# A change to a kernel

A Trainium2 kernel in raw Bass. Each change is traced through the code before it is run; then its result is given, and at the end why.

## The inputs

From the reference program:

~~~python
D_MODEL = 1024
BATCH = 1
SEQ = 512
DEPTH = 1
CHUNK = 64
MIX_WIDTH = D_MODEL
HG_WIDTH = MIX_WIDTH // 2
CONV_WIDTH = MIX_WIDTH - HG_WIDTH
HG_EXPAND = 128
HG_HEADS = HG_WIDTH // HG_EXPAND
HG_DK = HG_EXPAND
HG_DV = HG_WIDTH // HG_HEADS
CONV_K = 3
N_MEM = 256
XA_HEADS = 4
XA_HEAD_DIM = D_MODEL // XA_HEADS
D_FF = ((8 * D_MODEL // 3 + 255) // 256) * 256
IN_COLS = 4 * HG_WIDTH + 3 * CONV_WIDTH
EPS = 1e-6
kernel_name = "hymba_hgrn2_shortconv_macaron_block"
_drawn_inputs = setup_inputs
def setup_inputs(seed: int = 0) -> dict:
    key = jax.random.key(seed)
    ks = iter(jax.random.split(key, 32))
    def nrm(shape, scale):
        return jax.random.normal(next(ks), shape, jnp.float32) * scale
    def gain(shape):
        return 1.0 + nrm(shape, 0.02)
    L = DEPTH
    return {
        "x": nrm((BATCH, SEQ, D_MODEL), 1.0),
        "mem": nrm((BATCH, N_MEM, D_MODEL), 1.0),
        "ffn1_norm": gain((L, D_MODEL)),
        "ffn1_w_gu": nrm((L, D_MODEL, 2 * D_FF), D_MODEL ** -0.5),
        "ffn1_w_down": nrm((L, D_FF, D_MODEL), D_FF ** -0.5),
        "mix_norm": gain((L, D_MODEL)),
        "w_in": nrm((L, D_MODEL, IN_COLS), D_MODEL ** -0.5),
        "lb_logits": nrm((DEPTH + 1, HG_WIDTH), 0.5),
        "hg_norm": gain((L, HG_DV)),
        "conv_w": nrm((L, CONV_K, CONV_WIDTH), CONV_K ** -0.5),
        "conv_norm": gain((L, CONV_WIDTH)),
        "w_out": nrm((L, MIX_WIDTH, D_MODEL), MIX_WIDTH ** -0.5),
        "xa_norm": gain((L, D_MODEL)),
        "mem_norm": gain((L, D_MODEL)),
        "xa_wq": nrm((L, D_MODEL, D_MODEL), D_MODEL ** -0.5),
        "xa_wkv": nrm((L, D_MODEL, 2 * D_MODEL), D_MODEL ** -0.5),
        "xa_wo": nrm((L, D_MODEL, D_MODEL), D_MODEL ** -0.5),
        "ffn2_norm": gain((L, D_MODEL)),
        "ffn2_w_gu": nrm((L, D_MODEL, 2 * D_FF), D_MODEL ** -0.5),
        "ffn2_w_down": nrm((L, D_FF, D_MODEL), D_FF ** -0.5),
        "final_norm": gain((D_MODEL,)),
    }
def setup_inputs(seed=0):
    import zlib
    import numpy as np
    out = dict(_drawn_inputs(seed))
    spreads = {}
    factors = {'ffn1_norm': 5.079,
     'lb_logits': 3.118,
     'hg_norm': 8.0,
     'conv_norm': 4.782,
     'xa_norm': 8.0,
     'mem_norm': 8.0,
     'ffn2_norm': 8.0,
     'final_norm': 2.952}
    for name, (base, spread) in spreads.items():
        noise = np.random.default_rng([zlib.crc32(name.encode()), seed]).standard_normal(out[name].shape)
        drawn = base * np.exp(spread * noise) if base else spread * noise
        out[name] = __import__('jax').numpy.asarray(drawn.astype(out[name].dtype))
    for name, factor in factors.items():
        out[name] = (out[name] * factor).astype(out[name].dtype)
    return out
~~~

## The kernel

This version passes the check below. Parts that the changes do not touch are left out, as marked.

~~~python
import concourse.bass as bass
from concourse import mybir
from contextlib import ExitStack
D = 1024
T = 512
KC = D // 128
FF = 2816
FC = FF // 128
HEADS = 4
CC = 4
M = 256
XH = 4
CHUNK = 64
NCH = T // CHUNK
TT = T // 128
EPS = 1e-6
HALVES = [slice(0, T // 2), slice(T // 2, T)]
SLOTS = 4
UNIT = 1024
DOWN_SPLIT = [8, 8, 6]
LEVELS = [32, 16, 8, 4, 2, 1]
NL = len(LEVELS) + 1
MASK_COLS = 64 * len(LEVELS) + 128
U_FFN1 = 0
N_UP = 2 * FC
N_DOWN = KC * len(DOWN_SPLIT)
U_DOWN1 = U_FFN1 + N_UP
U_MIX = U_DOWN1 + N_DOWN
MIX_SLOTS = [("f", 0), ("q", 0), ("v", 0), ("v", 1), ("v", 2), ("v", 3),
# ... lines 30 to 32 left out
U_WOUT = U_MIX + len(MIX_SLOTS)
U_KT = U_WOUT + KC
XA_ORDER = [("q", 0), ("q", 1), ("vx", 0), ("S", 0), ("vx", 1), ("q", 2), ("T", 0), ("q", 3), ("O", 0),
            ("q", 4), ("S", 1), ("q", 5), ("q", 6), ("T", 1), ("S", 2), ("O", 1), ("q", 7), ("T", 2), ("S", 3), ("O", 2)]
XU = {}
# ... lines 38 to 42 left out
U_WO = _u
U_FFN2 = U_WO + KC
U_DOWN2 = U_FFN2 + N_UP
NU = U_DOWN2 + N_DOWN
PARAMS = {}
# ... lines 48 to 52 left out
NPAR = _at
HEAD_START = [1, 7, 12, 17]
HEAD_STEPS = [("A", 0), ("L", 0), ("L", 1), ("L", 2), ("K", 0), ("Q", 0), ("S", 0), ("O", 0), ("N", 0)]
STEPS = [[(kind, h, a) for h in range(HEADS) for r, (kind, a) in enumerate(HEAD_STEPS) if HEAD_START[h] + r == at]
# ... lines 57 to 59 left out
def block_kernel(nc, w_all, x_t, mem_t, params, consts_mask, ident_d, out):
# ... lines 61 to 63 left out
    ALU = mybir.AluOpType
    ACT = mybir.ActivationFunctionType
    AX = mybir.AxisListType
    MULT, ADD, SUB = ALU.mult, ALU.add, ALU.subtract
    ctx = ExitStack()
    with ctx:
        def sb(name, shape, dt=f32, where=ctx):
            return where.enter_context(nc.sbuf_tensor(name, shape, dt))
        def sem(name):
            return ctx.enter_context(nc.semaphore(name))
        raw = sb("raw", [128, SLOTS, UNIT])
        wh = sb("wh", [128, SLOTS, UNIT], f32r)
        wl = sb("wl", [128, SLOTS, UNIT], f32r)
        x = sb("x", [128, KC, T])
        xh = sb("xh", [128, KC, T], f32r)
        xl = sb("xl", [128, KC, T], f32r)
# ... lines 80 to 86 left out
        ones = sb("ones", [128, 128])
        ident = sb("ident", [128, 128])
        masks = sb("masks", [128, MASK_COLS], u8)
        par = sb("par", [128, NPAR])
# ... lines 91 to 104 left out
        V = sb("V", [128, TT, 512], f32, mix_mem)
        b = sb("b", [128, T], f32, mix_mem)
        restart = sb("restart", [128, T], f32, mix_mem)
        X = sb("X", [128, 2, T], f32, mix_mem)
# ... lines 109 to 112 left out
        S = sb("S", [128, NCH - 1, 128], f32, mix_mem)
# ... lines 114 to 135 left out
        P = ubuf[:, :, :].rearrange("p a t -> p (a t)").rearrange("p (t m) -> p t m", m=M)
        xa_mem.close()
        bank = [ctx.enter_context(nc.psum_tensor(f"bank{i}", [128, 512], f32)) for i in range(4)]
        score_bank = [ctx.enter_context(nc.psum_tensor(f"score{i}", [128, 512], f32)) for i in range(2)]
        o_bank = ctx.enter_context(nc.psum_tensor("o_bank", [128, 512], f32))
        n_bank = ctx.enter_context(nc.psum_tensor("n_bank", [128, 512], f32))
        raw_loaded = [sem(f"raw_loaded{i}") for i in range(SLOTS)]
        x_loaded = [sem(f"x_loaded{i}") for i in range(KC)]
        par_loaded = sem("par_loaded")
        mask_loaded = sem("mask_loaded")
        ident_loaded = sem("ident_loaded")
        mem_loaded = sem("mem_loaded")
        out_stored = sem("out_stored")
        half_done = sem("half_done")
        x_half = sem("x_half")
        sq_half = sem("sq_half")
        hi_ready = sem("hi_ready")
        lo_ready = sem("lo_ready")
        unit_used = sem("unit_used")
        group_read = sem("group_read")
        x_hi = sem("x_hi")
        x_lo = sem("x_lo")
# ... lines 158 to 207 left out
        def pcol(name, i):
            return par[:, PARAMS[name] + i:PARAMS[name] + i + 1]
        DIFFS = len(LEVELS) + 1
        EXPS = DIFFS + 1
        FN = {s_: i for i, s_ in enumerate([s_ for s_ in MIX_SLOTS if s_[0] in "qfg"])}
        SN = {s_: i for i, s_ in enumerate([s_ for s_ in MIX_SLOTS if s_[0] in "qg"])}
        G_UP1 = 0
        G_DOWN1 = G_UP1 + N_UP
        G_MIX = G_DOWN1 + KC
# ... lines 217 to 226 left out
        G_V = SLOT_GROUP[MIX_SLOTS.index(("v", 0))]
        G_WOUT = g
        G_KT = G_WOUT + KC
# ... lines 230 to 234 left out
        G_WO = g
        G_UP2 = G_WO + KC
        G_DOWN2 = G_UP2 + N_UP
        X_GROUP = [None, G_DOWN1, G_WOUT, G_WO, G_DOWN2]
        Q_X0, Q_X1, Q_CONV, Q_X2, Q_X3, Q_X4 = 0, 8, 16, 20, 28, 36
# ... lines 240 to 245 left out
        N = {n: i for i, n in enumerate(n_uses)}
        roots = [n for n in n_uses if isinstance(n, str) or n[0] == "N"]
        R = {n: i for i, n in enumerate(roots)}
        def score_no(h, a):
            return NL * h + a
        block = ctx.enter_context(nc.Block())
        @block.sync
        def _(sp):
            sp.dma_start(raw[:, 0, :], w_all[0, :, :]).then_inc(raw_loaded[0], 16)
            sp.dma_start(par[:, :], params).then_inc(par_loaded, 16)
            for m in range(KC):
                sp.dma_start(x[:, m, :], x_t[m, :, :]).then_inc(x_loaded[m], 16)
            for u in range(1, SLOTS):
                sp.dma_start(raw[:, u, :], w_all[u, :, :]).then_inc(raw_loaded[u], 16)
            sp.dma_start(gbuf[:, :, :].rearrange("p a t -> p (a t)")[:, 0:MASK_COLS], consts_mask)\
              .then_inc(mask_loaded, 16)
            sp.dma_start(ident[:, :], ident_d).then_inc(ident_loaded, 16)
            with sp.Fori(1, NU // SLOTS) as i:
                for c in range(SLOTS):
                    sp.wait_ge(lo_ready, i * SLOTS + (c - SLOTS + 1))
                    sp.dma_start(raw[:, c, :], w_all[bass.ds(i * SLOTS + c, 1), :, :].rearrange("a p n -> p (a n)"))\
                      .then_inc(raw_loaded[c], 16)
            for h in range(2):
                for m in range(0, KC, 2):
                    sp.wait_ge(cat_new, KC + KC * h + m + 2)
                    sp.dma_start(out[m:m + 2, :, HALVES[h]].rearrange("a p t -> p a t"), x[:, m:m + 2, HALVES[h]])\
                      .then_inc(out_stored, 16)
            sp.wait_ge(out_stored, 16 * KC)
        @block.gpsimd
        def _(pool):
            with pool.Fori(0, NU // SLOTS) as i:
                for c in range(SLOTS):
                    pool.wait_ge(hi_ready, i * SLOTS + (c + 1))
                    nc.gpsimd.tensor_tensor(wl[:, c, :], raw[:, c, :], wh[:, c, :].bitcast(f32), SUB)\
                        .then_inc(lo_ready, 1)
        @block.scalar
        def _(act):
            def hi(u):
                slot = u % SLOTS
                act.wait_ge(raw_loaded[slot], (u // SLOTS + 1) * 16)
                if u >= SLOTS:
                    act.wait_ge(unit_used, u + 1 - SLOTS)
                nc.scalar.activation(wh[:, slot, :], raw[:, slot, :], ACT.Copy).then_inc(hi_ready, 1)
            def ahead(u):
                if u + SLOTS < NU:
                    hi(u + SLOTS)
            def ahead_loop(first, i4, c):
                u = first + c + SLOTS
                slot = u % SLOTS
                act.wait_ge(raw_loaded[slot], i4 * (16 // SLOTS) + 16 * (u // SLOTS + 1))
                act.wait_ge(unit_used, i4 + (u + 1 - SLOTS))
                nc.scalar.activation(wh[:, slot, :], raw[:, slot, :], ACT.Copy).then_inc(hi_ready, 1)
            def square(src, n):
                if n >= 2:
                    act.wait_ge(sq_added, n - 1)
                nc.scalar.activation(sq[:, n % 2, :], src, ACT.Square).then_inc(sq_ready, 1)
            def new_x(phase, m, qn, split=True, i=None):
                xs = x[:, m, :] if i is None else x[:, bass.ds(i * 4 + m, 1), :].rearrange("p a t -> p (a t)")
                if i is None:
                    act.wait_ge(group_read, X_GROUP[phase] + m + 5)
                if split:
                    name = ["ffn1", "mix", "xa", "ffn2"][phase]
                    if i is None:
                        dst, gcol = xh[:, m, :], pcol(name, m)
                    else:
                        dst = xh[:, bass.ds(i * 4 + m, 1), :].rearrange("p a t -> p (a t)")
                        gcol = par[:, bass.ds(i * 4 + (gain[name] + m), 1)]
                    nc.scalar.activation(dst, xs, ACT.Copy, scale=gcol).then_inc(x_hi, 1)
                if i is None and qn + m >= 2:
                    act.wait_ge(sq_added, qn + m - 1)
                nc.scalar.activation(sq[:, (qn + m) % 2, :], xs, ACT.Square).then_inc(sq_ready, 1)
            own = [0]
            def link(ins):
                own[0] += 1
                ins.then_inc(act_step, 1)
                act.wait_ge(act_step, own[0])
            def inverse_root(name, dst, src, width):
                act.preload_act_table_set("natural_log_exp_and_others")
                act.wait_ge(n_done, N[name] + 1)
                link(nc.scalar.activation(dst, src, ACT.Ln, bias=eps, scale=1.0 / width))
                nc.scalar.activation(dst, dst, ACT.Exp, scale=-0.5).then_inc(rms_ready, 1)
            def ffn(norm, which):
                u0, g0, hb = (U_FFN1, G_UP1, 0) if which == 0 else (U_FFN2, G_UP2, FC)
                def up(i, j):
                    ahead_loop(u0, i * 4, 2 * j)
                    act.wait_ge(group_read, i * 4 + (g0 + 2 * j + 5))
                    nc.scalar.activation(gbuf[:, j, :], gbuf[:, j, :], ACT.Silu).then_inc(silu_ready, 1)
                    act.wait_ge(hid_new, i * 2 + (hb + j + 1))
                    ahead_loop(u0, i * 4, 2 * j + 1)
                    nc.scalar.activation(hid_h[:, bass.ds(i * (2 * T) + j * T, T)], ubuf[:, j, :], ACT.Copy)\
                        .then_inc(hid_hi, 1)
                for j in range(2):
                    if j == 0:
                        ahead(u0)
                        inverse_root(norm, rstd[:, :], n_bank[:, :], D)
                        act.wait_ge(group_read, g0 + 2 * j + 5)
                        nc.scalar.activation(gbuf[:, j, :], gbuf[:, j, :], ACT.Silu).then_inc(silu_ready, 1)
                        ahead(u0 + 1)
                    else:
                        ahead(u0 + 2)
                        act.wait_ge(group_read, g0 + 2 * j + 5)
                        nc.scalar.activation(gbuf[:, j, :], gbuf[:, j, :], ACT.Silu).then_inc(silu_ready, 1)
                        ahead(u0 + 3)
                    act.wait_ge(hid_new, hb + j + 1)
                    nc.scalar.activation(hid_h[:, j * T:(j + 1) * T], ubuf[:, j, :], ACT.Copy).then_inc(hid_hi, 1)
                with act.Fori(1, FC // 2) as i:
                    up(i, 0)
                    up(i, 1)
                ud = u0 + N_UP
                nd = len(DOWN_SPLIT)
                phase = 1 if which == 0 else 4
                qn = Q_X1 if which == 0 else Q_X4
                if which == 0:
                    with act.Fori(0, KC // 4) as i:
                        for m in range(4):
                            for c in range(nd):
                                if c == nd - 1:
                                    act.wait_ge(group_read, i * 4 + (X_GROUP[phase] + m + 5))
                                    act.wait_ge(sq_added, i * 4 + (qn + m - 1))
                                ahead_loop(ud, i * (4 * nd), m * nd + c)
                            new_x(phase, m, qn, True, i)
                else:
                    for m in range(KC):
                        for c in range(nd):
                            ahead(ud + m * nd + c)
                        if m < KC - 1:
                            new_x(phase, m, qn, False)
            act.preload_act_table_set("natural_log_exp_and_others")
            act.wait_ge(par_loaded, 16)
            for m in range(KC):
                act.wait_ge(x_loaded[m], 16)
                nc.scalar.activation(xh[:, m, :], x[:, m, :], ACT.Copy, scale=pcol("ffn1", m)).then_inc(x_hi, 1)
            act.wait_ge(hi_ready, 1)
            hi(1)
            for m in range(KC):
                if m in (2, 5):
                    hi(2 + m // 4)
                square(x[:, m, :], Q_X0 + m)
            act.wait_ge(consts_ready, 3)
            act.wait_ge(lb_diff, 1)
            nc.scalar.activation(lbs[:, 1:3, :], lbs[:, 1:3, :], ACT.Exp).then_inc(lb_exp, 1)
            ffn("ffn1", 0)
            def step(kind, h, a):
                f = fb[:, h % 2, :]
                if kind == "A":
                    act.preload_act_table_set("natural_log_exp_and_others")
                    act.wait_ge(lb_ready, 1)
                    link(nc.scalar.activation(f, f, ACT.Identity, bias=lbs[:, 5, h:h + 1], scale=lbs[:, 6, h:h + 1]))
                    nc.scalar.activation(lf, f, ACT.Ln).then_inc(lf_ready, 1)
                    nc.scalar.activation(f, f, ACT.Identity, bias=one, scale=-1.0).then_inc(k_ready, 1)
                if kind == "L":
                    for l in (2 * a, 2 * a + 1):
                        act.wait_ge(diff_ready, DIFFS * h + l + 1)
                        nc.scalar.activation(X[:, l % 2, :], X[:, l % 2, :], ACT.Exp).then_inc(exp_ready, 1)
                if kind == "K":
                    act.wait_ge(diff_ready, DIFFS * (h + 1))
                    nc.scalar.activation(kd[:, :], kd[:, :], ACT.Exp).then_inc(exp_ready, 1)
                    nc.scalar.activation(eb[:, :], b[:, :], ACT.Exp).then_inc(exp_ready, 1)
                if kind == "O":
                    act.wait_ge(o_done, h + 1)
                    nc.scalar.activation(osq[:, :], o_bank[:, :], ACT.Square).then_inc(osq_ready, 1)
                if kind == "N":
                    inverse_root(("N", h), osq[:, :], n_bank[:, :], 128)
                    act.wait_ge(cat_new, h + 1)
                    nc.scalar.activation(cat_h[:, h, :], onrm, ACT.Copy).then_inc(cat_hi, 1)
            for at, (kind, c) in enumerate(MIX_SLOTS):
                if at == 0:
# ... lines 413 to 455 left out
            for kind, i in XA_ORDER + [("T", 3), ("O", 3)]:
# ... lines 457 to 476 left out
                if kind == "T":
                    act.wait_ge(n_done, N["T", i] + 1)
                    for t, bk in enumerate((o_bank, n_bank)):
                        nc.scalar.activation(pTh[:, t, :], bk[:, :], ACT.Copy).then_inc(pt_hi, 1)
                if kind == "O":
                    act.wait_ge(n_done, N["O", i] + 1)
                    for d, bk in enumerate((o_bank, n_bank)):
                        nc.scalar.activation(cat_h[:, 2 * i + d, :], bk[:, :], ACT.Copy).then_inc(cat_hi, 1)
            for m in range(KC):
                ahead(U_WO + m)
# ... lines 487 to 490 left out
            for h, bk in enumerate((n_bank, o_bank)):
# ... lines 492 to 494 left out
                link(nc.scalar.activation(rstd[:, HALVES[h]], bk[:, HALVES[h]], ACT.Ln, bias=eps, scale=1.0 / D))
                nc.scalar.activation(rstd[:, HALVES[h]], rstd[:, HALVES[h]], ACT.Exp, scale=-0.5).then_inc(rms_ready, 1)
        @block.vector
        def _(dve):
            steps = [0]
            def link(ins):
                steps[0] += 1
                ins.then_inc(dve_step, 1)
                dve.wait_ge(dve_step, steps[0])
                return ins
            V_ = nc.vector
            V_.memset(ones[:, :], 1.0).then_inc(consts_ready, 1)
            V_.memset(one, 1.0).then_inc(consts_ready, 1)
            V_.memset(eps, EPS).then_inc(consts_ready, 1)
            link(V_.memset(acc[:, :], 0.0))
            V_.memset(rstd[:, :], 0.0).then_inc(group_read, 4)
            dve.wait_ge(raw_loaded[0], 16)
            V_.tensor_copy(wh[:, 0, :], raw[:, 0, :]).then_inc(hi_ready, 1)
            dve.wait_ge(par_loaded, 16)
            l0 = par[:, PARAMS["lb"]:PARAMS["lb"] + HEADS]
            l1 = par[:, PARAMS["lb"] + HEADS:PARAMS["lb"] + 2 * HEADS]
            link(V_.tensor_tensor(lbs[:, 0, :], l0, l1, ALU.max))
            V_.tensor_tensor(lbs[:, 1, :], l0, lbs[:, 0, :], SUB)
            V_.tensor_tensor(lbs[:, 2, :], l1, lbs[:, 0, :], SUB).then_inc(lb_diff, 1)
            def chunk_lo(phase, m, qn, i=None, split=True):
                off = 0 if i is None else i * 4
                if split:
                    name = ["ffn1", "mix", "xa", "ffn2"][phase]
                    if i is None:
                        xs, dh, dl, gcol = x[:, m, :], xh[:, m, :], xl[:, m, :], pcol(name, m)
                    else:
                        xs, dh, dl = (t[:, bass.ds(i * 4 + m, 1), :].rearrange("p a t -> p (a t)") for t in (x, xh, xl))
                        gcol = par[:, bass.ds(i * 4 + (gain[name] + m), 1)]
                    dve.wait_ge(x_hi, off + (KC * phase + m + 1))
                    V_.scalar_tensor_tensor(out=dl, in0=xs, scalar=gcol, in1=dh.bitcast(f32), op0=MULT, op1=SUB)\
                        .then_inc(x_lo, 1)
                add_squares(qn + m, off)
            def add_squares(n, off=0):
                dve.wait_ge(sq_ready, off + (n + 1))
                if n > 0:
                    dve.wait_ge(sq_added, off + n)
                V_.tensor_tensor(acc[:, :], acc[:, :], sq[:, n % 2, :], ADD).then_inc(sq_added, 1)
            def norm_of(name):
                dve.wait_ge(rms_ready, R[name] + 1)
                if name != "mix":
                    clear()
            cleared = [0]
            def clear():
                cleared[0] += 1
                V_.memset(acc[:, :], 0.0).then_inc(acc_clear, 1)
                dve.wait_ge(acc_clear, cleared[0])
            def update_x(m, g, u, scale, i=None, nd=1):
                off = 0 if i is None else i * 4
                xs = x[:, m, :] if i is None else x[:, bass.ds(i * 4 + m, 1), :].rearrange("p a t -> p (a t)")
                dve.wait_ge(unit_used, (0 if i is None else i * (4 * nd)) + (u + nd * (m + 1)))
                V_.scalar_tensor_tensor(out=xs, in0=bank[(g + m) % 4][:, :], scalar=scale, in1=xs,
                                        op0=MULT, op1=ADD).then_inc(group_read, 1)
            def ffn(norm, which):
                u0, g0, hb = (U_FFN1, G_UP1, 0) if which == 0 else (U_FFN2, G_UP2, FC)
                def up(i, j, first=False):
                    gi = 0 if first else i * 4
                    ji = 0 if first else i * 2
                    ga, gu = g0 + 2 * j, g0 + 2 * j + 1
                    dve.wait_ge(unit_used, gi + (u0 + 2 * j + 1))
                    V_.tensor_tensor(gbuf[:, j, :], bank[ga % 4][:, :], rstd[:, :], MULT).then_inc(group_read, 1)
                    dve.wait_ge(unit_used, gi + (u0 + 2 * j + 2))
                    V_.tensor_tensor(ubuf[:, j, :], bank[gu % 4][:, :], rstd[:, :], MULT).then_inc(group_read, 1)
                    dve.wait_ge(group_read, gi + (gu + 1 + 4))
                    dve.wait_ge(silu_ready, ji + (hb + j + 1))
                    V_.tensor_tensor(ubuf[:, j, :], ubuf[:, j, :], gbuf[:, j, :], MULT).then_inc(hid_new, 1)
                    dve.wait_ge(hid_hi, ji + (hb + j + 1))
                    hs = slice(j * T, (j + 1) * T) if first else bass.ds(i * (2 * T) + j * T, T)
                    V_.tensor_tensor(hid_l[:, hs], ubuf[:, j, :], hid_h[:, hs].bitcast(f32), SUB).then_inc(hid_lo, 1)
                norm_of(norm)
                up(0, 0, True)
                up(0, 1, True)
                with dve.Fori(1, FC // 2) as i:
                    up(i, 0)
                    up(i, 1)
                gd = g0 + N_UP
                if which == 0:
                    with dve.Fori(0, KC // 4) as i:
                        for m in range(4):
                            update_x(m, gd, U_DOWN1, 0.5, i, len(DOWN_SPLIT))
                            chunk_lo(1, m, Q_X1, i)
                else:
                    for m in range(KC - 1):
                        update_x(m, gd, U_DOWN2, 0.5, None, len(DOWN_SPLIT))
                        chunk_lo(4, m, Q_X4, None, False)
            for m in range(KC):
                dve.wait_ge(x_hi, m + 1)
                V_.scalar_tensor_tensor(out=xl[:, m, :], in0=x[:, m, :], scalar=pcol("ffn1", m),
                                        in1=xh[:, m, :].bitcast(f32), op0=MULT, op1=SUB).then_inc(x_lo, 1)
            for m in range(KC):
                add_squares(Q_X0 + m)
            dve.wait_ge(lb_exp, 1)
            link(V_.tensor_tensor(lbs[:, 3, :], lbs[:, 1, :], lbs[:, 2, :], ADD))
            link(V_.reciprocal(lbs[:, 4, :], lbs[:, 3, :]))
            link(V_.tensor_tensor(lbs[:, 5, :], lbs[:, 1, :], lbs[:, 4, :], MULT))
            V_.tensor_scalar(lbs[:, 6, :], lbs[:, 5, :], -1.0, 1.0, MULT, ADD).then_inc(lb_ready, 1)
# ... lines 595 to 602 left out
            def blocks(t_, m):
                return t_.rearrange("p (n s m) -> p n s m", s=2, m=m)
            def differences(h, a):
                m = LEVELS[a]
                nb = T // (2 * m)
                if h or a >= 2:
                    dve.wait_ge(score_done, score_no(h, a - 2) + 1 if a >= 2 else score_no(h - 1, a + 4) + 1)
                bb, xx = blocks(b[:, :], m), blocks(X[:, a % 2, :], m)
                mid = bb[:, :, 0, m - 1:m].to_broadcast([128, nb, m])
                V_.tensor_tensor(xx[:, :, 1, :], bb[:, :, 1, :], mid, SUB)
                V_.tensor_tensor(xx[:, :, 0, :], mid, bb[:, :, 0, :], SUB).then_inc(diff_ready, 1)
            def factors(h, a):
                m = LEVELS[a]
                xx, qq, kk = (blocks(t_, m) for t_ in (X[:, a % 2, :], qb[:, h % 2, :], fb[:, h % 2, :]))
                dve.wait_ge(exp_ready, EXPS * h + a + 1)
                V_.tensor_tensor(xx[:, :, 1, :], xx[:, :, 1, :], qq[:, :, 1, :], MULT)
                V_.tensor_tensor(xx[:, :, 0, :], xx[:, :, 0, :], kk[:, :, 0, :], MULT).then_inc(score_in, 1)
# ... lines 620 to 637 left out
            def step(kind, h, a):
                if kind == "A":
                    dve.wait_ge(lf_ready, h + 1)
                    link(V_.tensor_tensor_scan(b[:, :], restart[:, :], lf, 0.0, MULT, ADD))
                if kind == "L":
                    if a == 0:
                        dve.wait_ge(k_ready, h + 1)
                        dve.wait_ge(silu_done, SN["q", h] + 1)
                    differences(h, 2 * a)
                    differences(h, 2 * a + 1)
                    if a > 0:
                        take_scores(h, 2 * a - 2)
                        take_scores(h, 2 * a - 1)
                    factors(h, 2 * a)
                    factors(h, 2 * a + 1)
                if kind == "K":
                    b3 = b[:, :].rearrange("p (c t) -> p c t", t=CHUNK)
                    last = b3[:, :, CHUNK - 1:CHUNK].to_broadcast([128, NCH, CHUNK])
                    V_.tensor_tensor(kd[:, :].rearrange("p (c t) -> p c t", t=CHUNK), last, b3, SUB)\
                        .then_inc(diff_ready, 1)
                    take_scores(h, 4)
                    take_scores(h, 5)
                    dve.wait_ge(exp_ready, EXPS * h + DIFFS)
                    V_.tensor_tensor(kd[:, :], kd[:, :], fb[:, h % 2, :], MULT).then_inc(kd_ready, 1)
                if kind == "Q":
                    take_scores(h, 6)
                    dve.wait_ge(exp_ready, EXPS * (h + 1))
                    V_.tensor_tensor(qb[:, h % 2, :], qb[:, h % 2, :], eb[:, :], MULT).then_inc(qd_ready, 1)
                    dve.wait_ge(n_done, N["Q", h] + 1)
                    V_.tensor_copy(kdT[:, :, :], n_bank[:, :].rearrange("p (t k) -> p t k", t=TT))\
                        .then_inc(kdT_ready, 1)
                if kind == "S":
                    dve.wait_ge(n_done, N["S", h] + 1)
                    for c in range(NCH - 1):
                        u = (n_bank, o_bank)[c % 2][:, 128 * (c // 2):128 * (c // 2 + 1)]
                        if c == 0:
                            ins = V_.tensor_copy(S[:, 0, :], u)
                        else:
                            ins = V_.scalar_tensor_tensor(out=S[:, c, :], in0=S[:, c - 1, :],
                                                          scalar=eb[:, CHUNK * (c + 1) - 1:CHUNK * (c + 1)],
                                                          in1=u, op0=MULT, op1=ADD)
                        ins.then_inc(S_ready, 1)
                        dve.wait_ge(S_ready, (NCH - 1) * h + c + 1)
                if kind == "N":
                    dve.wait_ge(rms_ready, R["N", h] + 1)
                    V_.tensor_tensor(onrm, o_bank[:, :], osq[:, :], MULT).then_inc(o_read, 1)
                    dve.wait_ge(o_read, h + 1)
                    dve.wait_ge(silu_done, SN["g", h] + 1)
                    V_.scalar_tensor_tensor(out=onrm, in0=onrm, scalar=pcol("hgn", 0),
                                            in1=gb[:, h % 2, :], op0=MULT, op1=MULT).then_inc(cat_new, 1)
                    dve.wait_ge(cat_hi, h + 1)
                    V_.tensor_tensor(cat_l[:, h, :], onrm, cat_h[:, h, :].bitcast(f32), SUB)\
                        .then_inc(cat_lo, 1)
# ... lines 691 to 822 left out
        def _(pe):
            def product(out_, a, b_, first, last):
                nc.tensor.matmul(out_, a[0], b_[0], start=first, stop=False)
                nc.tensor.matmul(out_, a[0], b_[1], start=False, stop=False)
                return nc.tensor.matmul(out_, a[1], b_[0], start=False, stop=last)
            def wpair(slot, lo, hi_):
                return wh[:, slot, lo:hi_], wl[:, slot, lo:hi_]
            def group(u, g, off_u=None, off_g=None, x_phase=None, src=(xh, xl), cols_=T, ready=None):
                ou = 0 if off_u is None else off_u
                og = 0 if off_g is None else off_g
                slot = u % SLOTS
                pe.wait_ge(lo_ready, ou + (u + 1))
                pe.wait_ge(group_read, og + (g + 1))
                for k in range(KC):
                    if x_phase is not None:
                        pe.wait_ge(x_lo, KC * x_phase + k + 1)
                    if ready is not None:
                        pe.wait_ge(ready[0], ready[1] + k + 1)
                    last = product(bank[g % 4][:, 0:cols_], wpair(slot, 128 * k, 128 * k + 128),
                                   (src[0][:, k, :], src[1][:, k, :]), k == 0, k == KC - 1)
                last.then_inc(unit_used, 1)
            def n_wait(name):
                if N[name] == 0:
# ... lines 846 to 857 left out
            def sum_squares(name, added):
                pe.wait_ge(sq_added, added)
                n_wait(name)
                nc.tensor.matmul(n_bank[:, :], ones[:, :], acc[:, :], start=True, stop=True)\
                    .then_inc(n_done, 1)
            def ffn(which, norm, qn):
                u0, g0, hb = (U_FFN1, G_UP1, 0) if which == 0 else (U_FFN2, G_UP2, FC)
                ph = 0 if which == 0 else 3
                if which == 0:
                    pe.wait_ge(group_read, 1)
                    pe.wait_ge(hi_ready, 1)
                    for k in range(KC):
                        pe.wait_ge(x_hi, k + 1)
                        nc.tensor.matmul(bank[0][:, :], wh[:, 0, 128 * k:128 * k + 128], xh[:, k, :],
                                         start=(k == 0), stop=False)
                    pe.wait_ge(lo_ready, 1)
                    for k in range(KC):
                        pe.wait_ge(x_lo, k + 1)
                        nc.tensor.matmul(bank[0][:, :], wh[:, 0, 128 * k:128 * k + 128], xl[:, k, :],
                                         start=False, stop=False)
                        last = nc.tensor.matmul(bank[0][:, :], wl[:, 0, 128 * k:128 * k + 128], xh[:, k, :],
                                                start=False, stop=(k == KC - 1))
                    last.then_inc(unit_used, 1)
                    group(u0 + 1, g0 + 1)
                    sum_squares(norm, qn + KC)
                else:
                    for ks in (range(KC - 1), range(KC - 1, KC)):
                        for c in range(2):
                            pe.wait_ge(lo_ready, u0 + c + 1)
                            pe.wait_ge(group_read, g0 + c + 1)
                            for k in ks:
                                pe.wait_ge(x_lo, KC * ph + k + 1)
                                last = product(bank[(g0 + c) % 4][:, :], wpair((u0 + c) % SLOTS, 128 * k, 128 * k + 128),
                                               (xh[:, k, :], xl[:, k, :]), k == 0, k == KC - 1)
                            if k == KC - 1:
                                last.then_inc(unit_used, 1)
                    sum_squares(norm, qn + KC)
                for c in range(2, 4):
                    group(u0 + c, g0 + c)
                with pe.Fori(1, FC // 2) as i:
                    for c in range(4):
                        group(u0 + c, g0 + c, i * 4, i * 4)
                ud, gd, nd = u0 + N_UP, g0 + N_UP, len(DOWN_SPLIT)
                def down(m, i=None):
                    pe.wait_ge(group_read, (0 if i is None else i * 4) + (gd + m + 1))
                    j = 0
                    for c, n in enumerate(DOWN_SPLIT):
                        u = ud + m * nd + c
                        pe.wait_ge(lo_ready, (0 if i is None else i * (4 * nd)) + (u + 1))
                        for k in range(n):
                            if m == 0:
# ... lines 909 to 912 left out
                            j += 1
                        last.then_inc(unit_used, 1)
                if which == 0:
                    with pe.Fori(0, KC // 4) as i:
# ... lines 917 to 921 left out
                for h in range(2):
                    pe.wait_ge(group_read, gd + KC + h)
                    j = 0
                    for c, n in enumerate(DOWN_SPLIT):
                        u = ud + (KC - 1) * nd + c
                        if h == 0:
                            pe.wait_ge(lo_ready, u + 1)
                        for k in range(n):
                            hs = slice(j * T + T // 2 * h, j * T + T // 2 * (h + 1))
# ... lines 931 to 935 left out
                        if h == 1:
                            last.then_inc(unit_used, 1)
                    if h == 0:
                        last.then_inc(half_done, 1)
            def final_sum(h):
                if h == 0:
                    pe.wait_ge(sq_added, Q_X4 + KC - 1)
                    n_wait("final")
                pe.wait_ge(sq_half, h + 1)
                bk = (n_bank, o_bank)[h][:, HALVES[h]]
                nc.tensor.matmul(bk, ones[:, :], acc[:, HALVES[h]], start=True, stop=False)
                nc.tensor.matmul(bk, ones[:, :], sq[:, 1, HALVES[h]], start=False, stop=True).then_inc(n_done, 1)
            pe.wait_ge(consts_ready, 1)
            ffn(0, "ffn1", Q_X0)
            def step(kind, h, a):
                if kind in ("L", "K", "Q"):
                    first = {"L": 2 * a - 2, "K": 4, "Q": 6}[kind]
                    for l in range(first, min(first + 2, NL)) if first >= 0 else ():
                        s = score_no(h, l)
                        if l < len(LEVELS):
                            pe.wait_ge(score_in, len(LEVELS) * h + l + 1)
                            lhs = X[:, l % 2, :]
                            rhs = lhs.rearrange("p (t n s m) -> p t n s m", t=TT, s=2, m=LEVELS[l])[:, :, :, 1, :]
                            width = 64
                        else:
                            lhs = fb[:, h % 2, :]
                            rhs = qb[:, h % 2, :].rearrange("p (t s) -> p t s", t=TT)
                            width = 128
                        if s >= 2:
                            pe.wait_ge(score_read, s - 1)
                        for t in range(TT):
                            last = nc.tensor.matmul(score_bank[s % 2][:, width * t:width * (t + 1)],
                                                    lhs[:, 128 * t:128 * t + 128], rhs[:, t], start=True, stop=True)
                        last.then_inc(score_done, 1)
                if kind == "Q":
                    pe.wait_ge(kd_ready, h + 1)
                    if h == 0:
                        pe.wait_ge(ident_loaded, 16)
                    n_wait(("Q", h))
                    for t in range(TT):
                        ts = slice(128 * t, 128 * t + 128)
                        last = nc.tensor.transpose(n_bank[:, ts], kd[:, ts], ident[:, :])
                    last.then_inc(n_done, 1)
                if kind == "S":
                    pe.wait_ge(kdT_ready, h + 1)
                    pe.wait_ge(group_read, G_V + TT + 4)
                    n_wait(("S", h))
                    if h > 0:
                        pe.wait_ge(o_read, h)
                    for half, bk in enumerate((n_bank, o_bank)):
                        for c in range(half, NCH - 1, 2):
                            rows = slice(64 * half, 64 * half + 64)
                            last = nc.tensor.matmul(bk[:, 128 * (c // 2):128 * (c // 2 + 1)],
                                                    kdT[rows, c // 2, :], V[rows, c // 2, 128 * h:128 * h + 128],
                                                    start=True, stop=True)
                    last.then_inc(n_done, 1)
                if kind == "O":
                    pe.wait_ge(S_ready, (NCH - 1) * (h + 1))
                    pe.wait_ge(score_read, NL * (h + 1))
                    for t in range(TT):
                        ts = slice(128 * t, 128 * t + 128)
                        nc.tensor.matmul(o_bank[:, ts], V[:, t, 128 * h:128 * h + 128], attn[:, t, :],
                                         start=(t == 0), stop=False, skip_group_check=True)
                    pe.wait_ge(qd_ready, h + 1)
                    for c in range(1, NCH):
                        cs = slice(CHUNK * c, CHUNK * c + CHUNK)
                        last = nc.tensor.matmul(o_bank[:, cs], S[:, c - 1, :], qb[:, h % 2, cs],
                                                start=False, stop=(c == NCH - 1), skip_group_check=True)
                    last.then_inc(o_done, 1)
                if kind == "N":
                    pe.wait_ge(osq_ready, h + 1)
                    n_wait(("N", h))
                    nc.tensor.matmul(n_bank[:, :], ones[:, :], osq[:, :], start=True, stop=True).then_inc(n_done, 1)
# ... lines 1009 to 1035 left out
                def part(c, k):
                    return product(bank[(g0 + c) % 4][:, :], wpair((u0 + c) % SLOTS, 128 * k, 128 * k + 128),
                                   (cat_h[:, k, :], cat_l[:, k, :]), k == 0, k == KC - 1)
# ... lines 1039 to 1123 left out
    def k_major(mat):
        return mat.reshape(-1, 128, mat.shape[1]).transpose(1, 0, 2).reshape(128, -1)
    def cols128(mat, c):
        return k_major(mat[:, 128 * c:128 * c + 128])
    for u0, gu, down in ((U_FFN1, w["ffn1_w_gu"][0], w["ffn1_w_down"][0]), (U_FFN2, w["ffn2_w_gu"][0], w["ffn2_w_down"][0])):
# ... lines 1129 to 1150 left out
    for half in range(2):
# ... lines 1152 to 1155 left out
def _level_masks():
    import numpy as np
    s, t = np.arange(128)[:, None], np.arange(128)[None, :]
    masks = [(s // (2 * m) == t // (2 * m)) & (s % (2 * m) < m) & (t % (2 * m) >= m) for m in LEVELS]
    masks = [mask[:, np.arange(128) % (2 * m) >= m] for mask, m in zip(masks, LEVELS)]
    return np.concatenate(masks + [s == t], 1).astype(np.float32)
def kernel(**inputs):
# ... lines 1163 to 1166 left out
    x_t = np.ascontiguousarray(w["x"][0].T).reshape(KC, 128, T)
    mem_t = np.ascontiguousarray(w["mem"][0].T.reshape(KC, 128, M).transpose(1, 0, 2))
    def column(v):
        return v.reshape(-1, 128).T
    params = np.ascontiguousarray(np.concatenate([
        column(w["ffn1_norm"][0]), column(w["mix_norm"][0]), column(w["xa_norm"][0]), column(w["ffn2_norm"][0]),
        column(w["final_norm"]), column(w["mem_norm"][0]), column(w["hg_norm"][0]), column(w["conv_norm"][0]),
        column(w["conv_w"][0].reshape(-1)), column(w["lb_logits"].reshape(-1))], axis=1))
# ... lines 1175 to 1177 left out
    args = [nc.dram_tensor(n, a.shape, mybir.dt.from_np(a.dtype), kind="ExternalInput").ap() for n, a in arrays.items()]
    out = nc.dram_tensor("out_t", (KC, 128, T), mybir.dt.float32, kind="ExternalOutput").ap()
# ... lines 1180 to 1184 left out
~~~

## The check

Each version is built for the chip and then run in the instruction-level simulator with its race detector on. The run must end, and the outputs must be finite and agree with the reference within bounds. A version can fail by a data race, a semaphore race, a deadlock, NaN or inf, wrong values, a read of memory that it has not written, or a refusal by the build. The simulator fills memory that was never written with NaN and refuses most reads of bytes that still belong to an earlier tile.

## Change 1, to the kernel above

~~~diff
--- before.py
+++ after.py
@@ -140,6 +140,9 @@
         o_bank = ctx.enter_context(nc.psum_tensor("o_bank", [128, 512], f32))
         n_bank = ctx.enter_context(nc.psum_tensor("n_bank", [128, 512], f32))
         raw_loaded = [sem(f"raw_loaded{i}") for i in range(SLOTS)]
+        piece_loaded = [sem(f"piece_loaded{i}") for i in range(KC)]
+        piece_hi = sem("piece_hi")
+        piece_lo = sem("piece_lo")
         x_loaded = [sem(f"x_loaded{i}") for i in range(KC)]
         par_loaded = sem("par_loaded")
         mask_loaded = sem("mask_loaded")
@@ -251,12 +254,14 @@
         block = ctx.enter_context(nc.Block())
         @block.sync
         def _(sp):
-            sp.dma_start(raw[:, 0, :], w_all[0, :, :]).then_inc(raw_loaded[0], 16)
-            sp.dma_start(par[:, :], params).then_inc(par_loaded, 16)
-            for m in range(KC):
-                sp.dma_start(x[:, m, :], x_t[m, :, :]).then_inc(x_loaded[m], 16)
-            for u in range(1, SLOTS):
-                sp.dma_start(raw[:, u, :], w_all[u, :, :]).then_inc(raw_loaded[u], 16)
+            for k in range(KC):
+                sp.dma_start(x[:, k, :], x_t[k, :, :]).then_inc(x_loaded[k], 16)
+                if k == 0:
+                    sp.dma_start(par[:, :], params).then_inc(par_loaded, 16)
+                if k + 1 >= 2 and k + 1 < KC:
+                    sp.dma_start(raw[:, :, 128 * k + 128:128 * k + 256],
+                                 w_all[0:SLOTS, :, 128 * k + 128:128 * k + 256].rearrange("u p n -> p u n"))\
+                      .then_inc(piece_loaded[k + 1], 16)
             sp.dma_start(gbuf[:, :, :].rearrange("p a t -> p (a t)")[:, 0:MASK_COLS], consts_mask)\
               .then_inc(mask_loaded, 16)
             sp.dma_start(ident[:, :], ident_d).then_inc(ident_loaded, 16)
@@ -273,18 +278,18 @@
             sp.wait_ge(out_stored, 16 * KC)
         @block.gpsimd
         def _(pool):
-            with pool.Fori(0, NU // SLOTS) as i:
+            with pool.Fori(1, NU // SLOTS) as i:
                 for c in range(SLOTS):
                     pool.wait_ge(hi_ready, i * SLOTS + (c + 1))
-                    nc.gpsimd.tensor_tensor(wl[:, c, :], raw[:, c, :], wh[:, c, :].bitcast(f32), SUB)\
-                        .then_inc(lo_ready, 1)
+                    for half in (slice(0, UNIT // 2), slice(UNIT // 2, UNIT)):
+                        ins = nc.gpsimd.tensor_tensor(wl[:, c, half], raw[:, c, half], wh[:, c, half].bitcast(f32), SUB)
+                    ins.then_inc(lo_ready, 1)
         @block.scalar
         def _(act):
             def hi(u):
                 slot = u % SLOTS
-                act.wait_ge(raw_loaded[slot], (u // SLOTS + 1) * 16)
-                if u >= SLOTS:
-                    act.wait_ge(unit_used, u + 1 - SLOTS)
+                act.wait_ge(raw_loaded[slot], u // SLOTS * 16)
+                act.wait_ge(unit_used, u + 1 - SLOTS)
                 nc.scalar.activation(wh[:, slot, :], raw[:, slot, :], ACT.Copy).then_inc(hi_ready, 1)
             def ahead(u):
                 if u + SLOTS < NU:
@@ -292,7 +297,7 @@
             def ahead_loop(first, i4, c):
                 u = first + c + SLOTS
                 slot = u % SLOTS
-                act.wait_ge(raw_loaded[slot], i4 * (16 // SLOTS) + 16 * (u // SLOTS + 1))
+                act.wait_ge(raw_loaded[slot], i4 * (16 // SLOTS) + 16 * (u // SLOTS))
                 act.wait_ge(unit_used, i4 + (u + 1 - SLOTS))
                 nc.scalar.activation(wh[:, slot, :], raw[:, slot, :], ACT.Copy).then_inc(hi_ready, 1)
             def square(src, n):
@@ -320,7 +325,8 @@
                 ins.then_inc(act_step, 1)
                 act.wait_ge(act_step, own[0])
             def inverse_root(name, dst, src, width):
-                act.preload_act_table_set("natural_log_exp_and_others")
+                if name != "ffn1":
+                    act.preload_act_table_set("natural_log_exp_and_others")
                 act.wait_ge(n_done, N[name] + 1)
                 link(nc.scalar.activation(dst, src, ACT.Ln, bias=eps, scale=1.0 / width))
                 nc.scalar.activation(dst, dst, ACT.Exp, scale=-0.5).then_inc(rms_ready, 1)
@@ -336,8 +342,11 @@
                         .then_inc(hid_hi, 1)
                 for j in range(2):
                     if j == 0:
-                        ahead(u0)
+                        if which == 1:
+                            ahead(u0)
                         inverse_root(norm, rstd[:, :], n_bank[:, :], D)
+                        if which == 0:
+                            ahead(u0)
                         act.wait_ge(group_read, g0 + 2 * j + 5)
                         nc.scalar.activation(gbuf[:, j, :], gbuf[:, j, :], ACT.Silu).then_inc(silu_ready, 1)
                         ahead(u0 + 1)
@@ -370,17 +379,26 @@
                             ahead(ud + m * nd + c)
                         if m < KC - 1:
                             new_x(phase, m, qn, False)
+            for k in range(2):
+                ks = slice(128 * k, 128 * k + 128)
+                act.dma_start(raw[:, :, ks], w_all[0:SLOTS, :, ks].rearrange("u p n -> p u n"))\
+                   .then_inc(piece_loaded[k], 16)
             act.preload_act_table_set("natural_log_exp_and_others")
             act.wait_ge(par_loaded, 16)
-            for m in range(KC):
-                act.wait_ge(x_loaded[m], 16)
-                nc.scalar.activation(xh[:, m, :], x[:, m, :], ACT.Copy, scale=pcol("ffn1", m)).then_inc(x_hi, 1)
-            act.wait_ge(hi_ready, 1)
-            hi(1)
-            for m in range(KC):
-                if m in (2, 5):
-                    hi(2 + m // 4)
-                square(x[:, m, :], Q_X0 + m)
+            for k in range(KC):
+                ks = slice(128 * k, 128 * k + 128)
+                if k > 0:
+                    act.wait_ge(piece_loaded[k], 16)
+                    ins = nc.scalar.activation(wh[:, :, ks], raw[:, :, ks], ACT.Copy)
+                    if k < KC - 1:
+                        ins.then_inc(piece_hi, 1)
+                    else:
+                        ins.then_inc(hi_ready, SLOTS)
+                act.wait_ge(x_loaded[k], 16)
+                nc.scalar.activation(xh[:, k, :], x[:, k, :], ACT.Copy, scale=pcol("ffn1", k)).then_inc(x_hi, 1)
+                if k > 0:
+                    square(x[:, k - 1, :], Q_X0 + k - 1)
+            square(x[:, KC - 1, :], Q_X0 + KC - 1)
             act.wait_ge(consts_ready, 3)
             act.wait_ge(lb_diff, 1)
             nc.scalar.activation(lbs[:, 1:3, :], lbs[:, 1:3, :], ACT.Exp).then_inc(lb_exp, 1)
@@ -508,8 +526,8 @@
             V_.memset(eps, EPS).then_inc(consts_ready, 1)
             link(V_.memset(acc[:, :], 0.0))
             V_.memset(rstd[:, :], 0.0).then_inc(group_read, 4)
-            dve.wait_ge(raw_loaded[0], 16)
-            V_.tensor_copy(wh[:, 0, :], raw[:, 0, :]).then_inc(hi_ready, 1)
+            dve.wait_ge(piece_loaded[0], 16)
+            V_.tensor_copy(wh[:, :, 0:128], raw[:, :, 0:128]).then_inc(piece_hi, 1)
             dve.wait_ge(par_loaded, 16)
             l0 = par[:, PARAMS["lb"]:PARAMS["lb"] + HEADS]
             l1 = par[:, PARAMS["lb"] + HEADS:PARAMS["lb"] + 2 * HEADS]
@@ -581,11 +599,23 @@
                     for m in range(KC - 1):
                         update_x(m, gd, U_DOWN2, 0.5, None, len(DOWN_SPLIT))
                         chunk_lo(4, m, Q_X4, None, False)
-            for m in range(KC):
-                dve.wait_ge(x_hi, m + 1)
-                V_.scalar_tensor_tensor(out=xl[:, m, :], in0=x[:, m, :], scalar=pcol("ffn1", m),
-                                        in1=xh[:, m, :].bitcast(f32), op0=MULT, op1=SUB).then_inc(x_lo, 1)
-            for m in range(KC):
+            for k in range(KC):
+                ks = slice(128 * k, 128 * k + 128)
+                if k < KC - 1:
+                    dve.wait_ge(piece_hi, k + 1)
+                else:
+                    dve.wait_ge(hi_ready, SLOTS)
+                ins = V_.tensor_tensor(wl[:, :, ks], raw[:, :, ks], wh[:, :, ks].bitcast(f32), SUB)
+                if k < KC - 1:
+                    ins.then_inc(piece_lo, 1)
+                else:
+                    ins.then_inc(lo_ready, SLOTS)
+                dve.wait_ge(x_hi, k + 1)
+                V_.scalar_tensor_tensor(out=xl[:, k, :], in0=x[:, k, :], scalar=pcol("ffn1", k),
+                                        in1=xh[:, k, :].bitcast(f32), op0=MULT, op1=SUB).then_inc(x_lo, 1)
+                if k > 1:
+                    add_squares(Q_X0 + k - 2)
+            for m in range(KC - 2, KC):
                 add_squares(Q_X0 + m)
             dve.wait_ge(lb_exp, 1)
             link(V_.tensor_tensor(lbs[:, 3, :], lbs[:, 1, :], lbs[:, 2, :], ADD))
@@ -864,22 +894,29 @@
                 u0, g0, hb = (U_FFN1, G_UP1, 0) if which == 0 else (U_FFN2, G_UP2, FC)
                 ph = 0 if which == 0 else 3
                 if which == 0:
-                    pe.wait_ge(group_read, 1)
-                    pe.wait_ge(hi_ready, 1)
-                    for k in range(KC):
+                    pe.wait_ge(group_read, SLOTS)
+                    for k in range(KC - 2):
+                        pe.wait_ge(piece_hi, k + 1)
                         pe.wait_ge(x_hi, k + 1)
-                        nc.tensor.matmul(bank[0][:, :], wh[:, 0, 128 * k:128 * k + 128], xh[:, k, :],
-                                         start=(k == 0), stop=False)
-                    pe.wait_ge(lo_ready, 1)
-                    for k in range(KC):
+                        for c in range(SLOTS):
+                            nc.tensor.matmul(bank[c][:, :], wh[:, c, 128 * k:128 * k + 128], xh[:, k, :],
+                                             start=(k == 0), stop=False)
                         pe.wait_ge(x_lo, k + 1)
-                        nc.tensor.matmul(bank[0][:, :], wh[:, 0, 128 * k:128 * k + 128], xl[:, k, :],
-                                         start=False, stop=False)
-                        last = nc.tensor.matmul(bank[0][:, :], wl[:, 0, 128 * k:128 * k + 128], xh[:, k, :],
-                                                start=False, stop=(k == KC - 1))
-                    last.then_inc(unit_used, 1)
-                    group(u0 + 1, g0 + 1)
+                        for c in range(SLOTS):
+                            nc.tensor.matmul(bank[c][:, :], wh[:, c, 128 * k:128 * k + 128], xl[:, k, :],
+                                             start=False, stop=False)
+                        pe.wait_ge(piece_lo, k + 1)
+                        for c in range(SLOTS):
+                            nc.tensor.matmul(bank[c][:, :], wl[:, c, 128 * k:128 * k + 128], xh[:, k, :],
+                                             start=False, stop=False)
                     sum_squares(norm, qn + KC)
+                    pe.wait_ge(lo_ready, SLOTS)
+                    pe.wait_ge(x_lo, KC)
+                    for c in range(SLOTS):
+                        for k in range(KC - 2, KC):
+                            last = product(bank[c][:, :], wpair(c, 128 * k, 128 * k + 128),
+                                           (xh[:, k, :], xl[:, k, :]), False, k == KC - 1)
+                        last.then_inc(unit_used, 1)
                 else:
                     for ks in (range(KC - 1), range(KC - 1, KC)):
                         for c in range(2):
@@ -892,8 +929,8 @@
                             if k == KC - 1:
                                 last.then_inc(unit_used, 1)
                     sum_squares(norm, qn + KC)
-                for c in range(2, 4):
-                    group(u0 + c, g0 + c)
+                    for c in range(2, 4):
+                        group(u0 + c, g0 + c)
                 with pe.Fori(1, FC // 2) as i:
                     for c in range(4):
                         group(u0 + c, g0 + c, i * 4, i * 4)
@@ -946,6 +983,8 @@
                 nc.tensor.matmul(bk, ones[:, :], acc[:, HALVES[h]], start=True, stop=False)
                 nc.tensor.matmul(bk, ones[:, :], sq[:, 1, HALVES[h]], start=False, stop=True).then_inc(n_done, 1)
             pe.wait_ge(consts_ready, 1)
+            for _ in range(8):
+                nc.tensor.matmul(n_bank[:, 0:128], ones[:, :], ones[:, :], start=True, stop=True)
             ffn(0, "ffn1", Q_X0)
             def step(kind, h, a):
                 if kind in ("L", "K", "Q"):
~~~

### Trace

1. The diff, hunk by hunk.
 - New semaphores: `piece_loaded[0..7]`, `piece_hi`, `piece_lo`.
 - SP: loads x0, par, x1, then pieces 2 to 7 interleaved with x2 to x7. Each piece is 128 columns of all four `raw` slots.
 - Pool: its loop starts at 1, and each unit is split in two 512-column halves.
 - ACT `hi` and `ahead_loop`: the `raw_loaded` counts drop by 16.
 - `inverse_root` and `ffn`: no preload for "ffn1", and the first `ahead` moves.
 - ACT prologue: issues DMAs for pieces 0 and 1, then splits pieces 1 to 7 into `wh`, with `xh` and the squares interleaved.
 - DVE: splits piece 0 into `wh[:, :, 0:128]`, then makes all eight `wl` pieces, `xl` and the square sums.
 - PE: the first four groups run together into `bank[0..3]`, and eight warm-up matmuls go to `n_bank`.

2. Is every piece loaded once? SP at k=0 has k+1=1 and is skipped. k=1 gives piece 2, k=6 gives piece 7, and k=7 is excluded. ACT issues 0 and 1. Each has its own semaphore counting to 16. Both sides of each DMA are 128 x 4 x 128 fp32; the partition stays in dim 0 of `raw`. ACT may issue HWDGE copies. This is complete.

3. Are the `raw_loaded` values right? Units 0 to 3 no longer increment it. Unit 4 is loaded by SP at i=1, giving 16, and `hi(4)` waits `4 // 4 * 16` = 16. In the up loop, `i4*(16 // SLOTS)` with i4=4 adds 16 per trip. In the down loop i4=12 adds 48, three reloads per slot. Every printed caller of `hi` goes through `ahead`, so u is at least 4 and `unit_used >= u + 1 - SLOTS` is at least 1. The counts hold. Uses in the omitted lines cannot be checked.

4. Can SP overwrite `raw` early? At i=1 it waits `lo_ready` >= 1, 2, 3, 4, all met by the single `ins.then_inc(lo_ready, SLOTS)` on DVE's k=7 subtraction. That instruction follows `hi_ready >= 4`, set by ACT's k=7 copy after it awaited `piece_loaded[1..7]`; DVE awaited `piece_loaded[0]`. The VectorE and ScalarE queues are strict FIFO, so the earlier readers of `raw` are finished too. The reload is closed.

5. Pool at i=1, c=0 waits `hi_ready >= 5`, so ACT's `hi(4)` is complete, which waited `unit_used >= 1`. PE sets that only after `lo_ready >= 4`. Hence Pool's increments to `lo_ready` follow DVE's. Only the second half increments; each Q7 core serves its own partitions and takes its next share after its previous one, so that completion covers both halves.

6. Who increments `piece_hi`? DVE does, for piece 0:
 `V_.tensor_copy(wh[:, :, 0:128], raw[:, :, 0:128]).then_inc(piece_hi, 1)`, after `dve.wait_ge(piece_loaded[0], 16)`.
 ACT does, for pieces 1 to 6: `if k < KC - 1: ins.then_inc(piece_hi, 1)`, after `act.wait_ge(piece_loaded[k], 16)`.
 The question is whether ACT's first increment must follow DVE's.

7. ACT's waits before the k=1 copy are `par_loaded`, `x_loaded[0]` and `piece_loaded[1]`. None is signalled by DVE. The square of chunk 0 comes later, and `square` waits only for n >= 2. The first such wait is `sq_added >= 1` at ACT's k=3, after ACT has already issued the copies of pieces 1, 2 and 3. So three ACT increments can precede DVE's copy. The old code had `act.wait_ge(hi_ready, 1)` between DVE's increment and ACT's first; the diff removes it and puts nothing in its place.

8. Do the DMA issues order the two? ACT issues piece 0 before piece 1, but the Trainium skill's page "DMA: Bandwidth & Descriptors" says that DMAs on one queue are not completed in issue order and that only a full semaphore count shows landed data. Even with both landed, nothing holds ACT back for DVE's copy.

9. What do the waits then mean? PE executes `pe.wait_ge(piece_hi, 1)` and reads `wh[:, c, 0:128]`. If ACT's piece 1 arrives first, the value is 1 while `wh` piece 0 is unwritten. DVE's k=0 wait `piece_hi >= 1` is also meant to fence its own copy before `wh` is read for `wl`. Different, unordered increments can meet one threshold. Only the value 7 implies all of them, and PE never awaits it.

10. `piece_lo` has only DVE as incrementer, and PE's waits of 1 to 6 match k=0 to 5. `hi_ready` now comes from ACT alone in the printed lines. `x_hi` is from ACT and `x_lo` from DVE. No further mixed counter appears in the prologue.

11. PE accumulation: `start=(k == 0)` opens each of banks 0 to 3 once, one group per bank. For k=6 and 7, `product(..., False, k == KC - 1)` continues the groups. `group_read >= 4` is met by DVE's `rstd` memset. `lo_ready >= 4` covers pieces 6 and 7 of both `wh` and `wl`, and `x_lo >= 8` covers `xh` and `xl`.

12. Is there a cycle through the moved `sum_squares`? It waits for `sq_added` 8. DVE reaches that with ACT's squares and copies alone, none of which needs PE. `ahead(u0)` after `inverse_root` needs `unit_used` 1, which PE gives after the norm matmul without needing `rstd`. There is no deadlock.

13. The warm-up matmuls read `ones` after `consts_ready >= 1`, set by its memset. They write `n_bank` before its first norm, and the later norm uses `start=True` on the same in-order engine. `n_wait` is partly left out.

14. Weighing: the arithmetic, coverage and bank use hold. The fault is `piece_hi`, incremented by DVE and ACT with no order between them, while PE waits for low values. It exists on every schedule as a missing order, although the usual timing may let DVE's copy come first. The same gap could be reported as a race on `wh[:, :, 0:128]`, but the cause and probably the first report is the ambiguous semaphore wait. The forecast is a semaphore race.

Verdict before the run: it fails with a semaphore race (chance of passing: 6 in 100).

### Result

The version failed with a semaphore race.

~~~text
SemaphoreRace: Activation (I-171) increments semaphore 112:piece_hi from 1 to 2 and is not ordered after PE (I-2470)'s wait for it >= 1, which can be met by DVE (I-1240) (incremented it to 1) and also by this update: on hardware the wait may pass after either.
~~~

## Trying a fix

Steps 6 to 9 found it: I-1240 is DVE's piece-0 `tensor_copy`, I-171 an ACT piece copy, I-2470 the PE instruction waiting for `piece_hi` >= 1. ACT's increments must follow DVE's; one ACT wait at k=1 orders all six and protects every threshold.

~~~diff
--- before.py
+++ after.py
@@ -389,4 +389,6 @@
                 ks = slice(128 * k, 128 * k + 128)
                 if k > 0:
+                    if k == 1:
+                        act.wait_ge(piece_hi, 1)
                     act.wait_ge(piece_loaded[k], 16)
                     ins = nc.scalar.activation(wh[:, :, ks], raw[:, :, ks], ACT.Copy)
~~~

It should pass. ACT's six increments now come after DVE's, so each value of `piece_hi` has one fixed set of increments behind it, and an increment beyond a wait's count follows those it counted. The new wait could only deadlock if DVE's copy needed ACT later; it needs only `piece_loaded[0]`, whose DMA ACT issues earlier. The remaining risk is a second fault hidden behind the first, in the reload counts or left-out lines. Chance of passing: 88 in 100.

The patched version passed the check.

The run confirms the patch in the simulator; the patched version was not run on a chip. It cures the fault: `act.wait_ge(piece_hi, 1)` at k=1 puts DVE's increment before all six of ACT's. It gives up letting ACT copy piece 1 before DVE has copied piece 0, an order that only the shared counter needs. A semaphore of its own for piece 0 would avoid that.

## Why change 1 failed

An increment that a wait did not count is safe when it is ordered after the wait or after the increments that the wait counted; the message reports one that is ordered after neither. In the passing kernel, `act.wait_ge(hi_ready, 1)` put ACT's first increment of the shared `hi_ready` after DVE's. On a chip with ACT first, PE could read piece 0 of `wh` before it is written; that order was not run.

The trace in hindsight. The forecast before the first run was right, and by the true cause. Step 7 decided it, with step 9's account of what the low thresholds mean. The counts hold: `piece_hi` receives 1 from DVE and 6 from ACT, 7 in all, while PE waits for 1 to 6 and DVE for 1 to 7. The message settles step 14's doubt whether `wh` or the semaphore is reported first. Steps 3 and 13 note their dependence on left-out lines.

To carry over. When two engines increment one counter, check for each wait on it that every increment the wait does not count is ordered after that wait or after the increments that it counts. Where neither holds, passing the wait may not say which of the increments have come.
